# A change to a kernel

A Trainium2 kernel in raw Bass. Each change is traced through the code before it is run; then its result is given, and at the end why.

## The inputs

From the reference program:

~~~python
D_MODEL = 1024
BATCH = 1
SEQ = 256
DEPTH = 2
N_MIXERS = 2
ROPE_THETA = 500000.0
ROT_DIM = 16
Q_BLOCK = 128
NORM_EPS = 1e-6
NEG_INF = -1e30
DA_HEAD_DIM = 64
DA_V_DIM = 2 * DA_HEAD_DIM
DA_HEADS = D_MODEL // DA_V_DIM
NSA_HEAD_DIM = 64
NSA_HEADS = D_MODEL // NSA_HEAD_DIM
NSA_KV_GROUPS = 2
NSA_HEADS_PER_GROUP = NSA_HEADS // NSA_KV_GROUPS
NSA_CMP_BLOCK = 32
NSA_CMP_STRIDE = 16
NSA_CMP_HIDDEN = 4 * NSA_HEAD_DIM
NSA_SEL_BLOCK = 64
NSA_TOP_N = 16
NSA_WINDOW = 512
NSA_FORCE = 1e4
NSA_IN_DIM = NSA_HEADS * NSA_HEAD_DIM + 6 * NSA_KV_GROUPS * NSA_HEAD_DIM + 3 * NSA_HEADS
MOE_GROUPS = 4
MOE_EXPERTS_PER_GROUP = 8
MOE_EXPERTS = MOE_GROUPS * MOE_EXPERTS_PER_GROUP
MOE_TOP_K = 2
MOE_HIDDEN = D_MODEL // 4
GRID_W = 64
ROPE_THETA_2 = 10000.0
EPS = 1e-6
PLE_DIM = 256
MLA_HEADS = 8
MLA_Q_LORA = 256
MLA_KV_LORA = 128
MLA_NOPE = 64
MLA_ROPE = 32
MLA_V = 64
GLA_HEADS = 4
GLA_DK = 64
GLA_DV = 128
GLA_GATE_RANK = 16
GLA_GATE_NORM = 16.0
GLA_CHUNK = 64
def setup_inputs(seed=0):
    out = dict(first_inputs(seed))
    for name, value in second_inputs(seed + 1).items():
        if name != "x":
            out[name + "_2"] = value
    return out
def setup_inputs(seed=0):
    import zlib
    import numpy as np
    out = dict(_drawn_inputs(seed))
    spreads = {}
    factors = {'diff_lambda': 6.576,
     'diff_subln_g': 3.99,
     'nsa_cmp_pos': 8.0,
     'nsa_cmp_b1': 8.0,
     'moe_b_group': 8.0,
     'moe_b_expert': 6.658,
     'mla_q_norm_2': 8.0,
     'mla_kv_norm_2': 8.0,
     'gla_gate_w_fwd_2': 4.258,
     'gla_gate_b_fwd_2': 8.0,
     'gla_gate_w_bwd_2': 4.289,
     'gla_gate_b_bwd_2': 8.0,
     'gla_norm_2': 8.0,
     'gqa_q_norm_2': 8.0,
     'gqa_k_norm_2': 8.0,
     'ple_gate_b_2': 8.0}
    for name, (base, spread) in spreads.items():
        noise = np.random.default_rng([zlib.crc32(name.encode()), seed]).standard_normal(out[name].shape)
        drawn = base * np.exp(spread * noise) if base else spread * noise
        out[name] = __import__('jax').numpy.asarray(drawn.astype(out[name].dtype))
    for name, factor in factors.items():
        out[name] = (out[name] * factor).astype(out[name].dtype)
    return out
~~~

## The kernel

This version passes the check below. Parts that the changes do not touch are left out, as marked.

~~~python
import itertools
import math
from contextlib import ExitStack
import numpy as np
import concourse.bass as bass
from concourse import mybir
F32 = mybir.dt.float32
BF16 = mybir.dt.bfloat16
I32 = mybir.dt.int32
U32 = mybir.dt.uint32
ALU = mybir.AluOpType
ACT = mybir.ActivationFunctionType
AX = mybir.AxisListType.X
P = 128
T = 256
TT = T // P
D = 1024
C = D // P
# ... lines 19 to 21 left out
RING = 12
# ... lines 23 to 27 left out
NCMP = T // 16 - 1
E1, TOPK, E1_FF = 32, 2, 256
BLK = 32
E1_BLOCKS = (TOPK * T + E1 * (BLK - 1)) // BLK + 1
E1_GROUPS = E1_BLOCKS // 4
E1_FIXED = (0, 8, 16, 24)
E1_LATER = E1_GROUPS - 1
E1_PLACES = 4 * E1_LATER
# ... lines 36 to 50 stand in the diff
    return at
N_CONST = _layout()
N_FIRST = CONST["ones64"][0]
N_CST = CONST["eighth"][0]
# ... lines 55 to 61 left out
def shape_constants():
    c = np.zeros((P, N_CONST), np.float32)
    def put(name, a):
        at, n = CONST[name]
        c[:a.shape[0], at:at + n] = a
    def rotation(size, base, half, parts):
        r = np.zeros((P, P), np.float32)
        for b in range(base, parts, size):
            for i in range(half):
                r[b + half + i, b + i] = -1.0
                r[b + i, b + half + i] = 1.0
        return r
    i = np.arange(P)
    put("ident", np.eye(P, dtype=np.float32))
    put("ones", np.ones((P, P), np.float32))
    put("mean", np.full((P, P), 1.0 / D, np.float32))
    put("ones64", (i[:, None] // 64 == i[None, :] // 64).astype(np.float32))
    put("rot64", rotation(64, 0, 32, P))
    put("before", (i[:, None] < i[None, :]).astype(np.float32))
    same = i[:, None] // 64 == i[None, :] // 64
    put("tri_f", (same & (i[:, None] <= i[None, :])).astype(np.float32))
    put("tri_b", (same & (i[:, None] >= i[None, :])).astype(np.float32))
# ... lines 84 to 90 stand in the diff
    put("bump", np.broadcast_to(np.where(own < 0, BLK, 0).astype(np.float32), (P, E1)))
    put("first", np.broadcast_to(np.where(own < 0, -BLK, BLK * (E1_AWAY + own)).astype(np.float32), (P, E1)))
    put("spill", np.broadcast_to(np.where(own < 0, 0, -BLK - BLK * (E1_AWAY + own)).astype(np.float32), (P, E1)))
# ... lines 94 to 100 stand in the diff
        axis = rot_dim // 2
        inv = (np.float32(10000.0) ** (-np.arange(0, axis, 2, dtype=np.float32) / np.float32(axis))).astype(np.float32)
        ang = np.concatenate([row[:, None] * inv, col[:, None] * inv], axis=-1)
        return np.cos(ang).astype(np.float32).T, np.sin(ang).astype(np.float32).T
    cos, sin = axial(32)
    cm, sm = np.ones((96, T), np.float32), np.zeros((96, T), np.float32)
    cm[64:96], sm[64:96] = np.tile(cos, (2, 1)), np.concatenate([-sin, sin])
    put("cos_m", cm)
    put("sin_m", sm)
    cos, sin = axial(64)
    put("cos_g", np.tile(cos, (4, 1)))
    put("sin_g", np.tile(sin, (4, 1)))
    put("eighth", (np.arange(48)[None, :] - 16 == i[:, None] // 8).astype(np.float32))
    put("mod8", (np.arange(C)[None, :] == i[:, None] % 8).astype(np.float32))
    put("fold", (i[:, None] % 32 == np.arange(2 * NCMP)[None, :]).astype(np.float32))
    end = np.arange(NCMP) * 16 + 31
    put("cmp_ok", np.concatenate([(end[None, :] <= (i + P * tt)[:, None]) for tt in range(TT)], 1).astype(np.float32))
    put("cmp_bd", ((i[:, None] % 32 // 16 == np.arange(2)[None, :]) & (i[:, None] % 16 < NCMP)).astype(np.float32))
    inv = (np.float32(500000.0) ** (-np.arange(0, ROT_DIM, 2, dtype=np.float32) / np.float32(ROT_DIM))).astype(np.float32)
    turn = np.where(i % 64 < ROT_DIM // 2, -inv[i % 8], inv[i % 8])
    put("inv_freq", np.where(i % 64 < ROT_DIM, turn, 0.0).astype(np.float32)[:, None])
    return c
def program(nc, A, out):
    ctx = ExitStack()
    with ctx:
        sems = {}
        def S(name):
            if name not in sems:
                sems[name] = ctx.enter_context(nc.semaphore(name))
            return sems[name]
        def sb(name, shape, dt=F32):
            return ctx.enter_context(nc.sbuf_tensor(name, shape, dt))
        ps = ctx.enter_context(nc.psum_tensor("ps", [P, 8, 512], F32))
        ring = sb("ring", [P, RING, SLOT])
        cst = sb("cst", [P, N_CST])
        xT = sb("xT", [P, C, T])
# ... lines 137 to 145 stand in the diff
        cosd = sb("cosd", [P, 2, T])
        identb = sb("identb", [P, P], BF16)
        trib = sb("trib", [P, P], BF16)
        colsA = sb("colsA", [P, 3, P])
        rows1b = sb("rows1", [P, 1100])
        rows1 = rows1b[0:1, :]
        wrb = sb("wr", [P, 2 * C * 52])
        gwb = sb("gw", [P, 2, T])
        extra = sb("extra", [P, 1536])
        cpad = extra[:, 1280:1536].rearrange("p (k n) -> p k n", k=C)
        mod = sb("mod", [P, 2, 48])
        modA = sb("modA", [P, 5, C])
        st = sb("st", [P, T])
        pn = sb("pn", [P, 512])
        rtmp = sb("rtmp", [P, 512])
        mx = sb("mx", [P, 2, 16])
# ... lines 162 to 175 stand in the diff
        eighth, mod8 = chunk_places[:, 0:48], chunk_places[:, 48:56]
        turned1 = rows1b[:, 1024:1040].rearrange("p (a k) -> p a k", a=2)
        turned2 = rows1b[:, 1040:1072].rearrange("p (a l k) -> p a l k", a=2, l=2)
        eps_col = misc[:, 63:64]
        def K(name, parts=P):
            at, n = CONST[name]
            return cst[0:parts, at:at + n]
        ident = K("ident")
# ... lines 184 to 191 stand in the diff
        Yg = qT[:, 0:4, :].rearrange("p c t -> p (c t)")
        hid2, hidT2 = hid, pb[:, :, :].rearrange("p b n -> p (b n)").rearrange("p (c s) -> p c s", s=P)
        Yg2 = hid2
        def halves(x):
# ... lines 196 to 202 stand in the diff
                  [vt[:, 0:1024], vt[:, 1024:2048]],
                  [tiles(qT, 0, 4), tiles(qT, 4, 4)],
                  [tiles(hT, 0, 4), tiles(hT, 4, 4)],
                  [extra[:, 0:1536], cst[:, CONST["cos_g"][0]:CONST["cos_g"][0] + 512]],
                  [pb[:, :, :].rearrange("p b n -> p (b n)"), tiles(kT, 0, 4)],
                  [tiles(kT, 4, 4), sqb[:, :]]]
# ... lines 209 to 214 left out
        sq = kT[:, :, :].rearrange("p c t -> p (c t)")
        rowsA = qT[:, 0:2, :].rearrange("p c t -> p (c t)")[:, 0:3 * P].rearrange("p (a n) -> p a n", a=3)
        posi = yT[:, 2, :].bitcast(I32)
# ... lines 218 to 231 left out
        R1, at = {}, 0
# ... lines 233 to 409 left out
        for tt in range(TT):
# ... lines 411 to 561 left out
        def pn_columns(i, c, tt):
            first = next(b for b in pn_batch if i in b)[0] if i < 8 else 8
            at = 0
# ... lines 565 to 578 left out
        def step(kind, pairs, rows, first=True, last=True, out=None, scale=64 ** -0.5, coef=None, cmp=None):
# ... lines 580 to 599 left out
        for k, xs in st_span.items():
# ... lines 601 to 605 left out
        for k, xs in st_span.items():
# ... lines 607 to 636 left out
        at = [flat(qT)[:, 1024 * d:1024 * d + 1024].rearrange("p (a n) -> p a n", a=8) for d in range(2)]
        stt_ = [flat(kT)[:, 1024 * d:1024 * d + 1024].rearrange("p (c n v) -> p c n v", c=2, n=4) for d in range(2)]
        gE = [[vt[:, 0:512], vt[:, 512:1024], vt[:, 1024:1536]], [rt[:, 0:512], rt[:, 512:1024], scr[:, 0:512]]]
        kd = [v.rearrange("p (c t) -> p c t", c=2) for v in (vt[:, 1536:2048], scr[:, 512:1024])]
# ... lines 641 to 648 left out
        def rtv(first, n, parts=P, **kw):
            v = rt[0:parts, first:first + n]
            return v.rearrange("p (a n) -> p a n", **kw) if kw else v
        rt_lg = rtv(0, 72, a=TT)
        rt_g8, rt_m8, rt_oh4 = rtv(72, 16, a=TT), rtv(88, 16, a=TT), rtv(104, 8, a=TT)
        rt_le, rt_L = rtv(112, 64, a=TT), rtv(304, 64, a=TT)
# ... lines 655 to 676 stand in the diff
            for tt in range(TT):
                sp.dma_start(sq[:, 1024 * tt:1024 * tt + 1024], A["x"][0, P * tt:P * tt + P, :]).then_inc(S("x_in"), 16)
            def load(n, dst, src, wait=True):
                if n >= RING:
                    sp.wait_ge(S("slot_used"), n - RING + 1)
                sp.dma_start(dst, src).then_inc(S(f"slot{n % RING}"), 16)
# ... lines 683 to 720 left out
            def load_experts1(m):
# ... lines 722 to 724 left out
                def fixed(s):
                    n, (w, j) = n0 + s, divmod(s, 4)
                    sp.wait_ge(S("slot_used"), n - RING + 1)
                    sp.dma_start(ring[:, n % RING, :], srcs[w][m, E1_FIXED[j]]).then_inc(S(f"slot{n % RING}"), 16)
# ... lines 729 to 732 left out
                def routed(g, s, e, on):
                    n, w = n0 + 12 * g + s, s // 4
                    sp.wait_ge(S("slot_used"), n - RING + 1)
                    sp.dma_start(ring[:, n % RING, :], srcs[w][m, e], cond=on > 0).then_inc(S(f"slot{n % RING}"), 16)
                for s in range(12):
                    fixed(s)
                sp.wait_ge(S("ids_ready"), m + 1)
                for g in range(1, E1_GROUPS):
                    at = [block_at(g, j) for j in range(4)]
                    for s in range(12):
                        routed(g, s, *at[s % 4])
            def load_experts2(l):
# ... lines 745 to 756 left out
                def load_guests(gs):
                    for g in gs:
                        at = 0
                        for piece in guests[g]:
                            n = piece.shape[-1]
                            sp.dma_start(piece, rows(0, GUESTS[g])[:, at:at + n]).then_inc(S(f"guest{guest_batch(g)}"), 16)
# ... lines 763 to 781 left out
                sp.dma_start(hT[:, 0:2, :], A["p_2"][l, 0].rearrange("(a p) n -> p a n", p=P)).then_inc(S("p_in"), 16)
# ... lines 783 to 790 left out
                for half in range(2):
                    for s in range(44, 48):
                        n, cols = e2_slot[l, E2_GROUPS - 1, s], slice(1024 * half, 1024 * half + 1024)
                        if half == 0:
                            sp.wait_ge(S("slot_used"), n - RING + 1)
                        sp.dma_start(ring[:, n % RING, cols], rows(E2_GROUPS - 1, s)[:, cols])\
                            .then_inc(S(f"slot{n % RING}" if half else "first_halves"), 16)
# ... lines 798 to 824 left out
        def _(pe):
            mmul = nc.tensor.matmul
            def slot_in(n):
                pe.wait_ge(S(f"slot{n % RING}"), 16 * (n // RING + 1))
# ... lines 829 to 865 left out
            def pn_sums(b):
                for i in pn_batch[b]:
# ... lines 868 to 870 left out
                    for c in range(n // T):
                        for tt in range(TT):
                            for a in range(len(srcs)):
                                at = n * a + T * c + P * tt
# ... lines 875 to 877 left out
            def pn_spread(i):
# ... lines 879 to 882 left out
                for c in range(n // T):
                    for tt in range(TT):
                        for h in range(w):
                            at, m = pn_columns(i, c, tt).start + h, P // w
# ... lines 887 to 909 left out
            def norm(n):
                first = square_sum if n < 5 else mean_sum
# ... lines 912 to 939 left out
            def router_rows(m, bank, c0):
# ... lines 941 to 943 left out
                if m < 2:
                    mmul(ps[:, bank, c0:c0 + 36], K("ones", 1), rows1[0:1, RB0 + 36 * m:RB0 + 36 * m + 36],
                         start=False, stop=True)
                    for k in range(C):
                        r, at = 32 * (k // 2), 16 - 16 * (k % 2)
# ... lines 949 to 985 left out
            def ada_columns(xs, banks):
                pe.wait_ge(S("ada_evac"), 1 + xs[-1] + 1)
# ... lines 988 to 1015 left out
            def attention(name):
                xs = st_span[name]
# ... lines 1018 to 1102 left out
            def turn_heads(s):
# ... lines 1104 to 1106 left out
                for h, tt in itertools.product(range(2), range(TT)):
                    at = P * (2 * s + h)
                    last = tr(ps[:, 6 + s % 2, T * h + P * tt:T * h + P * tt + P], h_tok[:, tt, at:at + P])
                last.then_inc(S("pn_mm"), 1)
            def rank_of(sel, n, m):
                pe.wait_ge(S("sel_ready"), m + 1)
                mmul(ps[:, 5, 0:n], K("before"), sel[:, 0, :], start=True, stop=True)
                mmul(ps[:, 5, 64:64 + n], K("ones"), sel[:, 0, :], start=True, stop=False)
                return mmul(ps[:, 5, 64:64 + n], K("before"), sel[:, 1, :], start=False, stop=True)
            def route1(m):
                ada_part(ADA_FIRST + ADA_ROUTER[m], ps[:, 0, 0:T])
                idle_products(1, 4)
                sel = rt_sel(E1)
                pe.wait_ge(S("sel_ready"), m + 1)
                mmul(ps[0:32, 4, 320:321], sel[:, 0, :], K("ones")[:, 0:1], start=True, stop=False)
                mmul(ps[0:32, 4, 320:321], sel[:, 1, :], K("ones")[:, 0:1], start=False, stop=True)\
                    .then_inc(S("blocks_mm"), 1)
# ... lines 1124 to 1135 stand in the diff
            def route2(m):
                pe.wait_ge(S("aff_ready"), m - 1)
                for tt in range(TT):
                    last = tr(ps[0:E2, 5, 256 + P * tt:256 + P * tt + P], affL[:, 0, tt, 0:E2])
# ... lines 1140 to 1147 left out
            def gather():
                for k in range(C):
                    for tt in range(TT):
                        last = mmul(ps[:, 4 + k // 4, P * (k % 4):P * (k % 4) + P], h_tokk[:, tt, k, :],
# ... lines 1152 to 1154 left out
            def experts1(m):
                n0, ff, g0, x0 = slot_moe[m], E1_FF, E1_GROUPS * m, E1_HALVES * m
                def slot_of(g, s):
                    slot_in(n0 + 12 * g + s)
                    return ring[:, (n0 + 12 * g + s) % RING, :]
                def gather_first(half, bank):
                    for k in range(4 * half, 4 * half + 4):
                        for tt in range(TT):
                            last = mmul(ps[:, bank, P * (k % 4):P * (k % 4) + P], h_tokk[:, tt, k, :],
# ... lines 1164 to 1181 stand in the diff
                        w = [slot_of(g, 4 * a + j) for j in range(4)]
                        for k in range(C):
# ... lines 1184 to 1190 stand in the diff
                def scatter(g):
                    pe.wait_ge(S("e1_C"), g0 + g + 1)
                    for h in range(2):
                        pe.wait_ge(S(f"e1_Y{h}"), g0 + g + 1)
                        for c in range(4 * h, 4 * h + 4):
                            last = mmul(ps[:, 2 + c // 2, T * (c % 2):T * (c % 2) + T], Yg[:, P * c:P * c + P],
                                        Cgb[:, g % 2, :], start=(g == 0 and c % 2 == 0),
                                        stop=(g == E1_GROUPS - 1 and c % 2 == 1), skip_group_check=True)
                            if g == E1_GROUPS - 1 and c % 2:
                                last.then_inc(S("e1_y_mm"), 1)
                def hidden_T(g):
                    pe.wait_ge(S("e1_hid"), g0 + g + 1)
                    for c in range(2):
                        last = tr(ps[:, 6, P * c:P * c + P], hid[:, c:ff:2])
# ... lines 1205 to 1217 left out
                pe.wait_ge(S("e1_D"), E1_DISPATCHES * m + 1)
                gather_first(0, 0)
                gather_first(1, 6)
                for g in range(E1_GROUPS):
                    gate_up(g)
                    if g == 0:
                        pe.wait_ge(S("Lw_ready"), m + 1)
                        for a in range(4):
                            for tt in range(TT):
                                o0 = T * (a % 2) + P * tt
# ... lines 1228 to 1239 stand in the diff
                l = m - 2
                def slot_of(i, s):
                    if i == 0 and s in GUESTS:
# ... lines 1243 to 1247 left out
                    return halves(ring[:, e2_slot[l, i, s] % RING, :])
# ... lines 1249 to 1394 left out
            def gla_updates():
                await_need(pe, ("job", ev_gv[1]))
                pe.wait_ge(S("at_ready"), 2)
                for d in range(2):
                    for h in range(4):
                        c, half = h // 2, h % 2
# ... lines 1401 to 1446 left out
            mmul(ps[:, 7, 0:1], K("ones", 1), misc[0:1, 8:9], start=True, stop=True).then_inc(S("spread_mm"), 1)
# ... lines 1448 to 1543 left out
        def _(act):
            func = nc.scalar.activation
            chain = [0]
            def link(ins):
                chain[0] += 1
                ins.then_inc(S("act_chain"), 1)
                act.wait_ge(S("act_chain"), chain[0])
            def ada_row(x, bank):
                act.wait_ge(S("slot_used"), ada_slot(ADA_FIRST + x, 3) + 1)
                func(ada_rows[x], ps[:, bank, 0:T], ACT.Copy).then_inc(S("ada_evac"), 1)
# ... lines 1554 to 1620 left out
            def attention(name):
                xs = st_span[name]
# ... lines 1623 to 1684 left out
            def route1(m):
# ... lines 1686 to 1693 left out
                func(rt_c[:, 6:8], rt_c[:, 4:6], ACT.Exp).then_inc(S("e1_ready"), 1)
                tokens(m, 1)
                ada_row(ADA_ROUTER[m], 0)
            def route2(m):
                root(m)
                act.wait_ge(S("max_ready"), 2 * m + 2)
                for tt in range(TT):
                    last = func(affL[:, 0, tt, 0:E2], rt_lg[:, tt, 0:E2], ACT.Exp, bias=rt_c[:, tt:tt + 1],
                                accum_out=rt_c[:, 2 + tt:3 + tt])
# ... lines 1703 to 1705 left out
            def experts1(m):
                n0, ff, x0 = slot_moe[m], E1_FF, E1_HALVES * m
                def gathered_first(half, bank):
# ... lines 1709 to 1726 stand in the diff
                    act.wait_ge(S("slot_used"), n0 + 12 * g + 4)
                    func(sg[:, 0:ff], ps[:, 0, 0:ff], ACT.Silu).then_inc(S("e1_sg"), 1)
# ... lines 1729 to 1737 stand in the diff
            def experts2(m):
                l = m - 2
                def gathered(n):
                    for h in range(2):
                        act.wait_ge(S("xg_mm"), 2 * n - 1 + h)
                        for c in range(4):
                            by, add = gathered_gain(m, 4 * h + c)
                            last = func(xg[:, 4 * h + c, :], ps[:, 4 + h, P * c:P * c + P], ACT.Identity,
                                        scale=by, bias=add)
                        last.then_inc(S("xg_ready"), 1)
                gathered(E2_GROUPS * l + 1)
                for i in range(E2_GROUPS):
                    n = E2_GROUPS * l + i + 1
                    act.wait_ge(S("C_mm"), n)
                    func(Cg[:, :], ps[:, 6, 0:T], ACT.Copy).then_inc(S("C_ready"), 1)
                    if i == 1:
                        act.wait_ge(S("p_mm"), l + 1)
                        func(tiles(hT, 2, 2), ps[:, 7, :], ACT.Copy).then_inc(S("pT_ready"), 1)
# ... lines 1756 to 1764 left out
                    if final(l, i):
                        for which in range(2):
                            act.wait_ge(S("tail_mm"), which + 1)
                            func(tail_rows[which], psf(4, 2), ACT.Copy).then_inc(S("tail_rows"), 1)
                    act.wait_ge(S("slot_used"), e2_slot[l, i, 47] + 1)
                    for h in range(2):
                        func(Yg2[:, 512 * h:512 * h + 512], ps[:, 6 + h, :], ACT.Copy).then_inc(S(f"Y_ready{h}"), 1)
# ... lines 1772 to 1808 left out
            act.dma_start(posi, A["positions"].to_broadcast([P, T])).then_inc(S("others"), 16)
# ... lines 1810 to 1813 left out
            for a in range(4):
                func(pair_dst(xT, a), ps[:, a, :], ACT.Copy).then_inc(S("x_turned"), 1)
            squares(0)
            act.wait_ge(S("cols_mm"), 1)
            func(colsA[:, :, :].rearrange("p a n -> p (a n)"), ps[:, 4, 0:384], ACT.Copy).then_inc(S("cols_ready"), 1)
# ... lines 1819 to 1825 left out
            func(ada_rows01, ps[:, 0, :], ACT.Copy).then_inc(S("ada_evac"), 1)
# ... lines 1827 to 1836 left out
            for s in range(4):
                act.wait_ge(S("pn_mm"), s + 1)
                func(pair_dst(qT, s), ps[:, 6 + s % 2, :], ACT.Copy, scale=coef[:, 2:3]).then_inc(S("pn_sq"), 1)
# ... lines 1840 to 1856 left out
            func(vt[:, 0:512], ps[:, 7, :], ACT.Copy).then_inc(S("vt_ready"), 1)
            act.wait_ge(S("vt_mm"), 2)
            func(sc_rows.rearrange("p g t -> p (g t)"), ps[:, 6, :], ACT.Copy).then_inc(S("vt_ready"), 1)
# ... lines 1860 to 1905 left out
        def _(dve):
            V = nc.vector
            chain = [0]
            def link(ins):
                chain[0] += 1
                ins.then_inc(S("dve_chain"), 1)
                dve.wait_ge(S("dve_chain"), chain[0])
# ... lines 1913 to 2075 left out
            def attention(name, compress=None, weigh=None, turn=None):
                xs = st_span[name]
# ... lines 2078 to 2120 left out
            def route1(m):
# ... lines 2122 to 2129 left out
                V.tensor_scalar(rt_c[:, 0:2], rt_m8[:, :, 0], -1.0, None, ALU.mult).then_inc(S("max_ready"), 1)
# ... lines 2131 to 2138 left out
                lm = rt_le.rearrange("p a (g e) -> p a g e", g=4)
# ... lines 2140 to 2142 left out
                for tt in range(TT):
                    last = V.max(rt_m8[:, tt, :], rt_le[:, tt, :])
                link(last)
                for tt in range(TT):
                    last = V.max_index(i8[:, 1, tt, :], rt_m8[:, tt, :], rt_le[:, tt, :])
                V.tensor_tensor(rt_c[:, 4:6], rt_m8[:, :, 1], rt_m8[:, :, 0], ALU.subtract).then_inc(S("v10_ready"), 1)
                link(last)
                link(V.tensor_copy(rt_c[:, 10:14].rearrange("p (a t) -> p t a", a=2), i8[:, 1, :, 0:2]))
                link(V.tensor_tensor(rt_oh.rearrange("p b a n -> p (b a) n"),
                                     iota[:, 0:E1].rearrange("p (o n) -> p o n", o=1).to_broadcast([P, 4, E1]),
                                     rt_c[:, 10:14].rearrange("p (a o) -> p a o", o=1).to_broadcast([P, 4, E1]),
                                     ALU.is_equal))
                V.tensor_tensor(for_sel, rt_oh[:, 0, :, :], rt_oh[:, 1, :, :], ALU.add).then_inc(S("sel_ready"), 1)
                dve.wait_ge(S("blocks_mm"), 3 * m + 1)
# ... lines 2157 to 2170 stand in the diff
                over = rt_over.rearrange("p (o n) -> p o n", o=1).to_broadcast([P, TT, E1])
# ... lines 2172 to 2186 stand in the diff
                link(V.tensor_tensor(rt_new[:, 1:E1_PLACES], rt_count[:, 1:E1_PLACES], rt_count[:, 0:E1_PLACES - 1],
# ... lines 2188 to 2194 stand in the diff
                link(V.tensor_tensor(rt_c[:, 14:16], rt_c[:, 14:16], rt_c[:, 2:4], ALU.mult))
                link(V.reciprocal(Lw[:, 2, :], rt_c[:, 14:16]))
                V.tensor_tensor(Lw[:, 3, :], Lw[:, 2, :], rt_c[:, 6:8], ALU.mult).then_inc(S("Lw_ready"), 1)
# ... lines 2198 to 2202 left out
            def route2(m):
                deviation(m)
                logits(m)
                link(V.tensor_reduce(rt_c[:, 4:6], rt_lg[:, :, 0:E2], AX, ALU.max))
                V.tensor_scalar(rt_c[:, 0:2], rt_c[:, 4:6], -1.0, None, ALU.mult).then_inc(S("max_ready"), 1)
                dve.wait_ge(S("sum_ready"), 2 * m + 2)
                link(V.reciprocal(rt_c[:, 4:6], rt_c[:, 2:4]))
                for tt in range(TT):
                    last = V.tensor_scalar(affL[:, 0, tt, 0:E2], affL[:, 0, tt, 0:E2], rt_c[:, 4 + tt:5 + tt], None, ALU.mult)
# ... lines 2212 to 2217 left out
                V.tensor_scalar(rt_selT, rt_selT, 0.0, None, ALU.is_lt).then_inc(S("selT_ready"), 1)
                dve.wait_ge(S("sel_mm"), m - 1)
                sel = rt_sel(E2)
                V.tensor_copy(sel, ps[:, 5, 128:160].rearrange("p (a n) -> p a n", a=TT)).then_inc(S("sel_ready"), 1)
                dve.wait_ge(S("sel_ready"), m + 1)
# ... lines 2223 to 2238 stand in the diff
                                                  ALU.is_equal, ALU.add)
                last.then_inc(S("e1_D"), 1)
            def combine1(g):
                at = K("slot_col")[:, g:g + 1]
                link(V.scalar_tensor_tensor(rtmp[:, :], rows_of[:, 0, :], at, rows_of[:, 1, :], ALU.is_equal, ALU.mult))
                V.tensor_tensor(Cgb[:, g % 2, :], rtmp[:, 0:T], rtmp[:, T:2 * T], ALU.add).then_inc(S("e1_C"), 1)
# ... lines 2245 to 2250 stand in the diff
                    if (m, g) in LATE_ROUTER:
                        router_weights(LATE_ROUTER[m, g], 1, 256)
                    V.tensor_tensor(hid[:, 0:ff], sg[:, 0:ff], ps[:, 1, 0:ff], ALU.mult).then_inc(S("e1_hid"), 1)
                    dve.wait_ge(S("e1_hT_mm"), g0 + g + 1)
                    V.tensor_copy(hidT[:, 0:2, :].rearrange("p c s -> p (c s)"), ps[:, 6, 0:ff])\
                        .then_inc(S("e1_hidT"), 1)
                    if g == 0:
                        dve.wait_ge(S("lr_ready"), m + 1)
                        combine1(0)
# ... lines 2260 to 2268 stand in the diff
                    last = V.scalar_tensor_tensor(xT[:, c, :], ps[:, 2 + c // 2, T * (c % 2):T * (c % 2) + T],
                                                  mod[:, m, 40 + c:41 + c], xT[:, c, :], ALU.mult, ALU.add)
                    if c % 2:
                        last.then_inc(S("x_summed"), 1)
                dve.wait_ge(S("x_summed"), 4 * m + 4)
            def dispatch2(l, e):
                def blocks(x):
                    return x.rearrange("p (j s) -> p j s", j=4)
                def column(a, tt):
                    return affL[:, a, tt, e:e + 4].rearrange("p (j o) -> p j o", o=1).to_broadcast([P, 4, 32])
                io = iota[:, 1:33].rearrange("p (o s) -> p o s", o=1).to_broadcast([P, 4, 32])
                for tt in range(TT):
                    last = V.tensor_tensor(blocks(Dg[:, tt, :]), io, column(1, tt), ALU.is_equal)
                last.then_inc(S("D_ready"), 1)
                dve.wait_ge(S("D_ready"), E2_GROUPS * l + e // 4 + 1)
                for tt in range(TT):
                    last = V.tensor_tensor(blocks(DAg[:, tt, :]), blocks(Dg[:, tt, :]), column(0, tt), ALU.mult)
# ... lines 2286 to 2349 left out
            def gla_stage():
                for d in range(2):
                    dve.wait_ge(S("ln_ready"), d + 1)
                    V.scalar_tensor_tensor(la[d].rearrange("p a n -> p (a n)"), psf(4 + d), 0.0, lnb[d],
                                           ALU.min, ALU.subtract).then_inc(S("la_ready"), 1)
# ... lines 2355 to 2411 left out
            def spread_chunks(n):
                dve.wait_ge(S("late_params"), 16 * N_LATE)
                mask = mod8.rearrange("p (o j) -> p o j", o=1).to_broadcast([P, C, C])
                for a, v in enumerate((modA[:, n, :], mod[:, n // 2, 24 * (n % 2):24 * (n % 2) + 8])):
                    last = V.tensor_tensor(by_chunk[:, a, :, :], v.rearrange("p (k o) -> p k o", o=1)
                                           .to_broadcast([P, C, C]), mask, ALU.mult)
# ... lines 2418 to 2423 stand in the diff
            V.tensor_scalar(trib[:, :], K("before"), -NEG, None, ALU.mult)
            dve.wait_ge(S("others"), 32)
            lam = rows1[0:1, LAM0:LAM0 + 256].rearrange("p (a b d) -> p a b d", a=2, b=2)
            pr = rows1[0:1, 840:968].rearrange("p (a d) -> p a d", a=2)
            link(V.tensor_tensor(pr, lam[:, :, 0, :], lam[:, :, 1, :], ALU.mult))
            V.tensor_reduce(misc[0:1, 2:4], pr, AX, ALU.add).then_inc(S("lam_part"), 1)
# ... lines 2430 to 2498 left out
            link(V.tensor_scalar(rt[:, 400:430], K("cmp_ok"), NEG, -NEG, ALU.mult, ALU.add))
# ... lines 2500 to 2510 left out
            def mask_compressed():
# ... lines 2512 to 2517 left out
                V.tensor_tensor(PCf, PCf, rt[:, 440:472].rearrange("p (h o) -> p h o", o=1).to_broadcast([P, 32, NCMP]),
                                ALU.subtract).then_inc(S("sc_sub"), 1)
            def weigh_compressed():
# ... lines 2521 to 2530 left out
                V.tensor_tensor(PCf, PCf, rt[:, 480:512].rearrange("p (h o) -> p h o", o=1)
                                .to_broadcast([P, 32, NCMP]), ALU.mult).then_inc(S("pc_ready"), 1)
# ... lines 2533 to 2601 left out
~~~

## The check

Each version is built for the chip and then run in the instruction-level simulator with its race detector on. The run must end, and the outputs must be finite and agree with the reference within bounds. A version can fail by a data race, a semaphore race, a deadlock, NaN or inf, wrong values, a read of memory that it has not written, or a refusal by the build. The simulator fills memory that was never written with NaN and refuses most reads of bytes that still belong to an earlier tile.

## Change 1, to the kernel above

~~~diff
--- before.py
+++ after.py
@@ -36,15 +36,16 @@
 E1_AWAY = 64
 E2, E2_FF = 16, 1024
 E2_GROUPS = E2 // 4
-assert E1_BLOCKS % 4 == 0 and RING == 12
+PACKED = TOPK * T
+assert E1_BLOCKS % 4 == 0 and RING == 12 and E1_FIXED[0] == 0 and PACKED == 4 * P
 CONST = {}
 def _layout():
     at = 0
     for name, n in (("ident", P), ("ones", P), ("mean", P), ("before", P), ("inv_freq", 1),
-                    ("ones64", P), ("rot64", P), ("tri_b", P), ("iota", P), ("slots", 3 * P), ("tri_f", P),
-                    ("slot_col", E1_GROUPS), ("spill", E1), ("first", E1), ("bump", E1), ("limits", T // BLK), ("pair", E1_GROUPS // 2),
+                    ("ones64", P), ("rot64", P), ("iota", P), ("slots", P), ("tri_f", P), ("tri_b", P),
+                    ("slot_col", E1_GROUPS), ("spill", E1), ("first", E1), ("bump", E1), ("limits", T // BLK), ("step", 1),
+                    ("chunk", 4), ("fold", 2 * NCMP), ("cmp_ok", TT * NCMP), ("cmp_bd", 2),
                     ("cos_m", T), ("sin_m", T), ("cos_g", T), ("sin_g", T),
-                    ("fold", 2 * NCMP), ("cmp_ok", TT * NCMP), ("cmp_bd", 2),
                     ("eighth", 48), ("mod8", C)):
         CONST[name] = (at, n)
         at += n
@@ -84,7 +85,7 @@
     put("iota", np.broadcast_to(i.astype(np.float32), (P, P)))
     lane = BLK * E1_LATER * (i // BLK) + i % BLK
     fixed = BLK * (E1_AWAY + i // BLK) + i % BLK
-    put("slots", np.broadcast_to(np.concatenate([lane, lane + BLK, fixed]).astype(np.float32), (P, 3 * P)))
+    put("slots", np.broadcast_to(fixed.astype(np.float32), (P, P)))
     g = np.arange(E1_GROUPS)
     put("slot_col", np.where(g[None, :] == 0, fixed[:, None], lane[:, None] + BLK * (g[None, :] - 1)).astype(np.float32))
     own = np.array([E1_FIXED.index(e) if e in E1_FIXED else -1 for e in range(E1)])
@@ -94,7 +95,9 @@
     limits = np.broadcast_to((BLK * np.arange(T // BLK)).astype(np.float32), (E1, T // BLK)).copy()
     limits[list(E1_FIXED), 0] = 2 * T
     put("limits", limits)
-    put("pair", np.broadcast_to((2 * BLK * np.arange(E1_GROUPS // 2)).astype(np.float32), (P, E1_GROUPS // 2)))
+    put("chunk", np.broadcast_to((P * np.arange(4)).astype(np.float32), (P, 4)))
+    second = np.append(np.where(own < 0, 0, BLK), 0).astype(np.float32)
+    put("step", (second[1:] - second[:-1])[:, None])
     t = np.arange(T)
     def axial(rot_dim):
         row, col = (t // 64).astype(np.float32), (t % 64).astype(np.float32)
@@ -137,9 +140,10 @@
         hT = sb("hT", [P, C, T])
         qT = sb("qT", [P, C, T])
         kT = sb("kT", [P, C, T])
-        vt = sb("vt", [P, 2048])
+        both = sb("both", [P, 2 * 2048 + BLK])
+        vt = both[:, 0:2048]
+        yT = both[:, 2048:4096].rearrange("p (c t) -> p c t", c=C)
         oT = sb("oT", [P, C, T])
-        yT = sb("yT", [P, C, T])
         sqb = sb("sqb", [P, 1024])
         pb = sb("pb", [P, 2, 512])
         ptb = sb("ptb", [P, 2, 512])
@@ -162,14 +166,14 @@
         coef = sb("coef", [P, 8])
         gates = sb("gates", [P, TT, 48])
         rt = sb("rt", [P, 1100])
-        ids = sb("ids", [1, 2, E1_PLACES], I32)
+        ids = sb("ids", [1, 3, E1_PLACES], I32)
         Lw = sb("Lw", [P, 4, TT])
         affL = sb("affL", [P, 2, TT, E2 + 4])
         Dp = sb("Dp", [P, TT, 2 * P])
         Dg, DAg = Dp[:, :, 0:P], Dp[:, :, P:2 * P]
         Cgb = pn[:, :].rearrange("p (b t) -> p b t", b=2)
         Cg = Cgb[:, 0, :]
-        Lp = sb("Lp", [P, 2, TT, E1_GROUPS // 2])
+        Lp = sb("Lp", [P, 2, TT, 4])
         i8 = sb("i8", [P, 2, TT, 8], U32)
         misc = sb("misc", [P, 64])
         chunk_places = rows1b[:, 968:1024]
@@ -184,8 +188,10 @@
         iota = K("iota")
         h_tok = oT[:, :, :].rearrange("p c t -> p (c t)").rearrange("p (a d) -> p a d", a=TT)
         h_tokk = oT[:, :, :].rearrange("p c t -> p (c t)").rearrange("p (a k q) -> p a k q", a=TT, k=C)
-        xpair = [vt[:, :].rearrange("p (k s) -> p k s", k=C),
-                 yT[:, :, :].rearrange("p c t -> p (c t)").rearrange("p (k s) -> p k s", k=C)]
+        packed = both[:, 0:4096].rearrange("p (k s) -> p k s", k=C)
+        packed_from = bass.AP(packed.tensor, packed.offset, [list(packed.ap[0]), [PACKED, C], [1, PACKED + BLK]])
+        xblk = [hT[:, 4 * b:4 * b + 4, :].rearrange("p c t -> p (c t)").rearrange("p (k s) -> p k s", k=C) for b in range(2)]
+        Dk = [Dp[:, :, :], kT[:, 1:3, :]]
         rows_of = sqb[:, :].rearrange("p (a n) -> p a n", a=2)
         hid = kT[:, 0:4, :].rearrange("p c t -> p (c t)")
         hidT = kT[:, 4:8, :].rearrange("p c t -> p (c t)").rearrange("p (c s) -> p c s", s=P)
@@ -196,7 +202,8 @@
             return [x[:, 512 * a:512 * a + 512] for a in range(x.shape[-1] // 512)]
         def tiles(x, c0, n):
             return x[:, c0:c0 + n, :].rearrange("p c t -> p (c t)")
-        const4 = CONST["slots"][0], CONST["cos_m"][0]
+        const4 = CONST["slots"][0], CONST["slots"][0] + 512
+        assert const4[1] + 512 <= CONST["cos_g"][0]
         guests = [[tiles(yT, 0, 4), tiles(yT, 4, 4)],
                   [tiles(cosd, 0, 2), wrb[:, 0:512], rows1b[:, 0:1024]],
                   [tiles(gwb, 0, 2), rtmp[:, :]] + [cst[:, at:at + 512] for at in const4],
@@ -655,22 +662,18 @@
         rt_oh = rt[:, 176:304].rearrange("p (b a n) -> p b a n", b=2, a=TT)
         rt_c, rt_e, rt_t8 = rtv(432, 20), rtv(452, 8), rtv(460, 8, 32)
         rt_t8b = rtv(1072, 16)
-        rt_nblk, rt_nblkB, rt_base, rt_cmp = rtv(468, 1, 32), rtv(470, P, 32), rtv(600, 35), rtv(640, E1_PLACES, 32)
+        rt_nblk, rt_nblkB, rt_base, rt_cmp = rtv(468, 1, 32), rtv(470, P, 32), rtv(600, 67), rtv(916, E1_PLACES, 32)
+        rt_done, rt_end, rt_shift, rt_countB = rtv(304, E1_PLACES, 32), rtv(350, 1, 32), rtv(352, 1, 32), rtv(690, P, 32)
+        rt_ohat = rt[:, 690:818].rearrange("p (b a n) -> p b a n", b=2, a=TT)
         rt_rank, rt_over, rt_at = rtv(820, 64, a=TT), rtv(884, 32), rtv(980, 64, a=TT)
         rt_selT, rt_m8e = rtv(700, T, E2), rtv(960, 8, E2)
         rt_new, rt_count = rtv(700, E1_PLACES, 1), rtv(750, E1_PLACES, 1)
         def rt_sel(n):
             return rtv(368, TT * n, a=TT)
         D0 = st[:, :].rearrange("p (a n) -> p a n", a=TT)
-        E1_PAIRS = E1_GROUPS // 2
-        E1_HALVES = 2 + 2 * E1_PAIRS
-        E1_DISPATCHES = 1 + E1_PAIRS
+        E1_HALVES = 6
+        E1_DISPATCHES = 3
         LATE_ROUTER = {(0, 2): 2, (0, 4): 3}
-        def pair_slots(p):
-            return 2 * P if p < E1_PAIRS - 1 else P
-        def e1_gather_at(g):
-            p = (g + 1) // 2
-            return (p, (g + 1) % 2) if p < E1_PAIRS else None
         block = ctx.enter_context(nc.Block())
         @block.sync
         def _(sp):
@@ -1124,12 +1127,14 @@
                 rank_of(sel, E1, m).then_inc(S("rank_mm"), 1)
                 pe.wait_ge(S("blocks_ready"), 2 * m + 1)
                 mmul(ps[:, 4, 64:96], rt_nblkB, K("before")[0:32, 0:32], start=True, stop=True)
+                mmul(ps[:, 4, 99:131], rt_countB, K("before")[0:32, 0:32], start=True, stop=True)
                 mmul(ps[:, 4, 96:97], rt_nblkB, K("ones")[0:32, 0:1], start=True, stop=True)
                 mmul(ps[0:32, 4, 98:99], K("before")[0:32, 0:32], rt_nblk, start=True, stop=True)\
                     .then_inc(S("blocks_mm"), 1)
                 idle_products(1, 1)
                 pe.wait_ge(S("blocks_ready"), 2 * m + 2)
-                mmul(ps[0:1, 4, 256:256 + E1_PLACES], K("ones")[0:32, 0:1], rt_cmp, start=True, stop=True)\
+                mmul(ps[0:1, 4, 256:256 + E1_PLACES], K("ones")[0:32, 0:1], rt_cmp, start=True, stop=True)
+                mmul(ps[0:1, 4, 400:400 + E1_PLACES], rt_shift, rt_done, start=True, stop=True)\
                     .then_inc(S("blocks_mm"), 1)
                 ada_columns([ADA_ROUTER[m]], (5,))
                 idle_products(1, 5)
@@ -1164,18 +1169,16 @@
                                         D0[:, tt, :], start=(tt == 0), stop=(tt == 1))
                     last.then_inc(S("e1_xg_mm"), 1)
                 def gather_half(p, half, bank):
-                    if half == 0:
-                        pe.wait_ge(S("e1_D"), E1_DISPATCHES * m + p + 2)
-                    n = pair_slots(p)
                     for k in range(4 * half, 4 * half + 4):
                         for tt in range(TT):
-                            last = mmul(ps[:, bank + k % 4 // 2, T * (k % 2):T * (k % 2) + n], h_tokk[:, tt, k, :],
-                                        Dp[:, tt, 0:n], start=(tt == 0), stop=(tt == 1))
+                            last = mmul(ps[:, bank + k % 4 // 2, T * (k % 2):T * (k % 2) + T], h_tokk[:, tt, k, :],
+                                        Dk[p][:, tt, :], start=(tt == 0), stop=(tt == 1))
                     last.then_inc(S("e1_xg_mm"), 1)
                 def gate_up(g):
-                    xs = xpair[(g - 1) // 2 % 2 if g else 1]
-                    s0 = P * ((g - 1) % 2) if g else 0
-                    pe.wait_ge(S("e1_xg_ready"), x0 + (min(g + 3, E1_HALVES) if g else 1))
+                    if g:
+                        pe.wait_ge(S("e1_xs"), E1_LATER * m + g)
+                    else:
+                        pe.wait_ge(S("e1_xg_ready"), x0 + 1)
                     for a in range(2):
                         if a == 1 and (m, g) in LATE_ROUTER:
                             router_rows(LATE_ROUTER[m, g], 1, 256)
@@ -1184,7 +1187,7 @@
                             if g == 0 and a == 0 and k == 4:
                                 pe.wait_ge(S("e1_xg_ready"), x0 + 2)
                             for j in range(4):
-                                last = mmul(ps[32 * j:32 * j + 32, a, 0:ff], xs[:, k, s0 + 32 * j:s0 + 32 * j + 32],
+                                last = mmul(ps[32 * j:32 * j + 32, a, 0:ff], xblk[g % 2][:, k, 32 * j:32 * j + 32],
                                             w[j][:, ff * k:ff * k + ff], start=(k == 0), stop=(k == C - 1))
                                 if k == C - 1:
                                     last.then_inc(S("slot_used"), 1)
@@ -1228,12 +1231,18 @@
                                 last = mmul(ps[:, 2 + a // 2, o0:o0 + P], Lw[:, a, tt:tt + 1].to_broadcast([P, P]), ident,
                                             start=True, stop=True)
                         last.then_inc(S("lr_mm"), 1)
+                        pe.wait_ge(S("e1_D"), E1_DISPATCHES * m + 2)
                         gather_half(0, 0, 4)
                     if g:
                         scatter(g - 1)
                     hidden_T(g)
-                    if (at := e1_gather_at(g)) is not None:
-                        gather_half(*at, 0)
+                    if g == 0:
+                        gather_half(0, 1, 0)
+                        pe.wait_ge(S("e1_D"), E1_DISPATCHES * m + 3)
+                        pe.wait_ge(S("lr_ready"), m + 1)
+                        gather_half(1, 0, 2)
+                        pe.wait_ge(S("e1_xg_ready"), x0 + 3)
+                        gather_half(1, 1, 4)
                     down(g)
                 scatter(E1_GROUPS - 1)
             def experts2(m):
@@ -1709,18 +1718,23 @@
                     act.wait_ge(S("e1_xg_mm"), x0 + half + 1)
                     for c in range(4):
                         by, add = gathered_gain(m, 4 * half + c)
-                        last = func(xpair[1][:, 4 * half + c, 0:P], ps[:, bank, P * c:P * c + P],
+                        last = func(xblk[0][:, 4 * half + c, :], ps[:, bank, P * c:P * c + P],
                                     ACT.Identity, scale=by, bias=add)
                     last.then_inc(S("e1_xg_ready"), 1)
                 def gathered(p, half, bank):
                     act.wait_ge(S("e1_xg_mm"), x0 + 2 * p + half + 3)
-                    n = pair_slots(p)
                     for c in range(4):
                         k = 4 * half + c
                         by, add = gathered_gain(m, k)
-                        last = func(xpair[p % 2][:, k, 0:n], ps[:, bank + c // 2, T * (c % 2):T * (c % 2) + n],
+                        last = func(packed[:, k, T * p:T * p + T], ps[:, bank + c // 2, T * (c % 2):T * (c % 2) + T],
                                     ACT.Identity, scale=by, bias=add)
                     last.then_inc(S("e1_xg_ready"), 1)
+                def blocks(g):
+                    for j in range(4):
+                        q = E1_LATER * j + g - 1
+                        at = act.value_load(ids[0:1, 2, q:q + 1], min_val=0, max_val=PACKED)
+                        last = func(xblk[g % 2][:, :, 32 * j:32 * j + 32], packed_from[:, :, bass.ds(at, BLK)], ACT.Copy)
+                    last.then_inc(S("e1_xs"), 1)
                 gathered_first(0, 0)
                 gathered_first(1, 6)
                 for g in range(E1_GROUPS):
@@ -1729,9 +1743,12 @@
                     if g == 0:
                         act.wait_ge(S("lr_mm"), m + 1)
                         func(sqb[:, :], psf(2, 2), ACT.Copy).then_inc(S("lr_ready"), 1)
-                        gathered(0, 0, 4)
-                    if (at := e1_gather_at(g)) is not None:
-                        gathered(*at, 0)
+                        for p, half, bank in ((0, 0, 4), (0, 1, 0), (1, 0, 2), (1, 1, 4)):
+                            gathered(p, half, bank)
+                        act.wait_ge(S("e1_xg_ready"), x0 + E1_HALVES)
+                        act.wait_ge(S("ids_ready"), m + 1)
+                    if g + 1 < E1_GROUPS:
+                        blocks(g + 1)
                     act.wait_ge(S("slot_used"), n0 + 12 * g + 12)
                     for h in range(2):
                         func(Yg[:, 512 * h:512 * h + 512], ps[:, 6 + h, :], ACT.Copy).then_inc(S(f"e1_Y{h}"), 1)
@@ -2157,14 +2174,19 @@
                 link(V.tensor_copy(rt_c[0:32, 16:17], ps[0:32, 4, 320:321]))
                 link(V.tensor_scalar(rt_t8, K("limits", 32), rt_c[0:32, 16:17], None, ALU.is_lt))
                 link(V.tensor_reduce(rt_nblk, rt_t8, AX, ALU.add))
+                V.tensor_scalar(rt_countB, K("ones")[0:32, :], rt_c[0:32, 16:17], None, ALU.mult)
                 V.tensor_scalar(rt_nblkB, K("ones")[0:32, :], rt_nblk, None, ALU.mult).then_inc(S("blocks_ready"), 1)
+                link(V.scalar_tensor_tensor(rt_shift, rt_nblk, -float(BLK), rt_c[0:32, 16:17], ALU.mult, ALU.add))
+                link(V.tensor_tensor(rt_shift, rt_shift, K("step", 32), ALU.add))
                 dve.wait_ge(S("rank_mm"), m + 1)
                 link(V.tensor_tensor(rt_rank, ps[:, 5, 0:128].rearrange("p (a n) -> p a n", a=TT)[:, :, 0:E1],
                                      K("bump").rearrange("p (o n) -> p o n", o=1).to_broadcast([P, TT, E1]), ALU.add))
                 link(V.tensor_tensor(rt_at, rt_rank, K("first").rearrange("p (o n) -> p o n", o=1)
                                      .to_broadcast([P, TT, E1]), ALU.add))
                 dve.wait_ge(S("blocks_mm"), 3 * m + 2)
-                link(V.tensor_copy(rt_base, ps[:, 4, 64:99]))
+                link(V.tensor_copy(rt_base, ps[:, 4, 64:131]))
+                link(V.tensor_tensor(rt_end, rt_base[0:32, 34:35], rt_nblk, ALU.add))
+                V.tensor_scalar(rt_done, iota[0:32, 0:E1_PLACES], rt_end, None, ALU.is_ge)
                 V.tensor_scalar(rt_cmp, iota[0:32, 0:E1_PLACES], rt_base[0:32, 34:35], None, ALU.is_ge)\
                     .then_inc(S("blocks_ready"), 1)
                 link(V.scalar_tensor_tensor(rt_over, rt_base[:, 0:E1], float(BLK), K("spill"), ALU.mult, ALU.add))
@@ -2172,15 +2194,10 @@
                 link(V.scalar_tensor_tensor(rt_rank, rt_rank, float(BLK), over, ALU.is_ge, ALU.mult))
                 link(V.tensor_tensor(rt_at, rt_at, rt_rank, ALU.add))
                 for a in range(2):
-                    last = V.tensor_tensor(rt_oh[:, a, :, :], rt_oh[:, a, :, :], rt_at, ALU.mult)
+                    last = V.tensor_tensor(rt_ohat[:, a, :, :], rt_oh[:, a, :, :], rt_at, ALU.mult)
                 link(last)
-                link(V.tensor_reduce(Lw[:, 0:2, :], rt_oh, AX, ALU.add))
+                link(V.tensor_reduce(Lw[:, 0:2, :], rt_ohat, AX, ALU.add))
                 dispatch_first()
-                link(V.tensor_tensor(Lp[:, :, :, :].rearrange("p b a n -> p (b a) n"),
-                                     Lw[:, 0:2, :].rearrange("p b (a o) -> p (b a) o", o=1)
-                                     .to_broadcast([P, 2 * TT, E1_GROUPS // 2]),
-                                     K("pair").rearrange("p (o n) -> p o n", o=1)
-                                     .to_broadcast([P, 2 * TT, E1_GROUPS // 2]), ALU.subtract))
                 dve.wait_ge(S("blocks_mm"), 3 * m + 3)
                 V.tensor_scalar(ids[0:1, 0, :], ps[0:1, 4, 256:256 + E1_PLACES], -1.0, None, ALU.add)
                 link(V.tensor_copy(rt_count, ps[0:1, 4, 256:256 + E1_PLACES]))
@@ -2188,7 +2205,21 @@
                                      ALU.not_equal))
                 link(V.memset(rt_new[:, 0:E1_PLACES:E1_LATER], 1.0))
                 V.scalar_tensor_tensor(ids[0:1, 1, :], iota[0:1, 0:E1_PLACES], rt_base[0:1, 32:33], rt_new,
-                                       ALU.is_lt, ALU.mult).then_inc(S("ids_ready"), 1)
+                                       ALU.is_lt, ALU.mult)
+                link(V.scalar_tensor_tensor(rt_count, iota[0:1, 0:E1_PLACES], float(BLK), ps[0:1, 4, 400:400 + E1_PLACES],
+                                            ALU.mult, ALU.add))
+                V.tensor_scalar(ids[0:1, 2, :], rt_count, float(BLK), float(PACKED), ALU.add, ALU.min)\
+                    .then_inc(S("ids_ready"), 1)
+                link(V.tensor_tensor(rt_rank, ps[:, 5, 0:128].rearrange("p (a n) -> p a n", a=TT)[:, :, 0:E1],
+                                     rt_base[:, 35:67].rearrange("p (o n) -> p o n", o=1).to_broadcast([P, TT, E1]), ALU.add))
+                for a in range(2):
+                    last = V.tensor_tensor(rt_oh[:, a, :, :], rt_oh[:, a, :, :], rt_rank, ALU.mult)
+                link(last)
+                link(V.tensor_reduce(rt_e[:, 0:4].rearrange("p (b a) -> p b a", b=2), rt_oh, AX, ALU.add))
+                link(V.tensor_tensor(Lp[:, :, :, :].rearrange("p b a n -> p (b a) n"),
+                                     rt_e[:, 0:4].rearrange("p (b o) -> p b o", o=1).to_broadcast([P, 2 * TT, 4]),
+                                     K("chunk").rearrange("p (o n) -> p o n", o=1).to_broadcast([P, 2 * TT, 4]),
+                                     ALU.subtract))
                 dve.wait_ge(S("sum_ready"), 2 * m + 2)
                 dve.wait_ge(S("e1_ready"), m + 1)
                 link(V.tensor_scalar(rt_c[:, 14:16], rt_c[:, 6:8], 1.0, None, ALU.add))
@@ -2223,16 +2254,14 @@
                 dve.wait_ge(S("rank_mm"), m + 1)
                 rk = ps[:, 5, 0:128].rearrange("p (a n) -> p a n", a=TT)[:, :, 0:E2]
                 link(V.scalar_tensor_tensor(affL[:, 1, :, 0:E2], rk, 1.0, sel, ALU.add, ALU.mult))
-            def dispatch1(pair):
-                n = pair_slots(pair)
-                slots = K("slots")[:, 0:n]
-                for tt in range(TT):
-                    link(V.tensor_scalar(Dp[:, tt, 0:n], slots, Lp[:, 0, tt, pair:pair + 1], None, ALU.is_equal))
-                    last = V.scalar_tensor_tensor(Dp[:, tt, 0:n], slots, Lp[:, 1, tt, pair:pair + 1], Dp[:, tt, 0:n],
-                                                  ALU.is_equal, ALU.add)
+            def dispatch1(half):
+                for tt, c in itertools.product(range(TT), range(2)):
+                    d, n = Dk[half][:, tt, P * c:P * c + P], 2 * half + c
+                    link(V.tensor_scalar(d, iota, Lp[:, 0, tt, n:n + 1], None, ALU.is_equal))
+                    last = V.scalar_tensor_tensor(d, iota, Lp[:, 1, tt, n:n + 1], d, ALU.is_equal, ALU.add)
                 last.then_inc(S("e1_D"), 1)
             def dispatch_first():
-                fixed = K("slots")[:, 2 * P:3 * P]
+                fixed = K("slots")
                 for tt in range(TT):
                     link(V.tensor_scalar(D0[:, tt, :], fixed, Lw[:, 0, tt:tt + 1], None, ALU.is_equal))
                     last = V.scalar_tensor_tensor(D0[:, tt, :], fixed, Lw[:, 1, tt:tt + 1], D0[:, tt, :],
@@ -2245,6 +2274,7 @@
             def experts1(m):
                 n0, ff, g0, x0 = slot_moe[m], E1_FF, E1_GROUPS * m, E1_HALVES * m
                 dispatch1(0)
+                dispatch1(1)
                 for g in range(E1_GROUPS):
                     dve.wait_ge(S("e1_sg"), g0 + g + 1)
                     dve.wait_ge(S("slot_used"), n0 + 12 * g + 8)
@@ -2260,9 +2290,6 @@
                         dve.wait_ge(S("e1_C"), g0 + 1)
                     if g + 1 < E1_GROUPS:
                         combine1(g + 1)
-                    if g % 2 == 0 and g // 2 + 1 < E1_PAIRS:
-                        dve.wait_ge(S("e1_xg_mm"), x0 + g + 4)
-                        dispatch1(g // 2 + 1)
                 for c in range(C):
                     if c % 2 == 0:
                         dve.wait_ge(S("e1_y_mm"), 4 * m + c // 2 + 1)
@@ -2418,6 +2445,7 @@
                 last.then_inc(S("mod_ready"), 1)
             V.memset(affL[:, :, :, E2:E2 + 4], -1.0)
             V.memset(eps_col, EPS)
+            V.memset(both[:, 4096:4096 + BLK], 0.0)
             V.memset(cpad[:, :, :], 0.0).then_inc(S("zeroed"), 1)
             dve.wait_ge(S("consts"), 16)
             V.tensor_copy(identb[:, :], ident)
~~~

### Trace

1. Hunks in order.
- Constants: adds PACKED=512; the layout shrinks `slots` to 128 and adds `step`, `chunk`; `pair` goes.
- `both` [P,4128] replaces `vt` and `yT`.
- `ids` gains row 2; `Lp` gets 4 columns.
- Views `packed`, `packed_from`, `xblk` (hT), `Dk` (Dp, kT 1:3).
- `const4` moves.
- `rt` places: rt_base 600:667, rt_cmp 916:960, rt_done 304:348, rt_end 350, rt_shift 352, rt_countB and rt_ohat 690:818. E1_HALVES=6, E1_DISPATCHES=3.
- PE route1: new products to bank 4 at 99:131 and 400:444.
- PE experts1: all four half gathers in trip 0, banks 4-5, 0-1, 2-3, 4-5; semaphore e1_xs.
- ACT: fills `packed`, then `blocks(g)` copies at a loaded offset.
- DVE route1: shift, done, row 2 of ids, and a second read of bank 5.
- DVE experts1: both dispatches before the loop; one memset of the pad.

2. Sizes. E1_BLOCKS=(512+992)//32+1=48, so groups are 12, E1_LATER 11, E1_PLACES 44. `packed_from` ends at 7*512+544=4096+32=4128, exactly the width of `both`. With offset 512 and k=7, the read is of 4096:4128, written by `V.memset(both[:, 4096:4096 + BLK], 0.0)`. For k<7 the spill reads the next chunk's first columns, which are written. The bytes are therefore initialised. The memset stands before the `zeroed` increment and early in the DVE stream, long before routing.

3. Is the offset right? For place q the block start should be prefix(e)+32(q-base(e)), plus 32 if e is fixed. The code forms 32q plus, over experts with end<=q, count-32*nblk+step, plus 32. `step` telescopes to second[e]-second[0], and second[0]=32 because E1_FIXED[0]==0, so the added BLK cancels it. Check q=0 with expert 0 holding 40 tokens: limit 0 is 512, nblk=1, end=1, nothing done, offset 32: correct. Check q past the last block, all done: 32(q-total)+512-32+32>=512, and min gives 512. A real block starts at 511 at most, so the range 0..512 holds. The arithmetic is sound. Foreign rows in a block are finite and no token's combine slot names them.

4. Overlaps in `rt`. rt_ohat reuses rt_countB; it is written after the wait for blocks_mm 3m+2, raised by the third product after the one reading rt_countB, and matmuls complete in order. rt_new 700:744 and rt_count 750:794 are written after the linked reduce of rt_ohat. rt_cmp 916:960 misses rt_over (to 916) and rt_at (from 980). rt_done 304:348 takes rt_L's place; any uses of rt_L would be in lines left out.

5. Bank 4. Column 97 of the copy 64:131 was already inside the former 64:99. New 99:131 lies clear of 96:97 and 98:99, each group is a single matmul with start and stop, so clearing bits loses nothing. Row 400:444 is read before ids_ready and before dispatch1 raises e1_D, which gates the next bank-4 gather in experts1. New operands are one PSUM input per DVE instruction: legal.

6. Gathers in trip 0. gather_half(0,0,4) waits e1_D 3m+2 (D0 gives 3m+1, dispatch1(0) gives 3m+2). gather_half(0,1,0) writes banks 0 and 1 after hidden_T(0), whose e1_hid follows both the ACT read of bank 0 and the DVE read of bank 1. (1,0,2) writes 2-3 after lr_ready. (1,1,4) waits x0+3, raised after ACT emptied 4-5. The counts on e1_xg_mm are 2 first halves plus 4, matching x0+2p+half+3 up to x0+6. Nothing collides.

7. Blocks. Trip 0: ACT waits x0+6 and ids_ready, then blocks(1) writes xblk[1]; gate_up(1) waits e1_xs 11m+1. Trip 5: blocks(6) overwrites xblk[0], last read by gate_up(4), whose slot_used counts ACT has passed. Trip 11: no blocks(12); gate_up(11) waits 11m+11. scatter(0) overwrites banks 2-5 only after e1_Y0, which ACT raises after its gathered reads. hid uses kT tile 0 and hidT tile 4, clear of Dk[1] at tiles 1-2. Whether guest loads into hT or yT for experts2 start early depends on lines left out.

8. Now the second read of the ranks: `link(V.tensor_tensor(rt_rank, ps[:, 5, 0:128]...[:, :, 0:E1], rt_base[:, 35:67]...))`. Does anything write bank 5 before it? PE route1, right after raising the third blocks_mm, runs `ada_columns([ADA_ROUTER[m]], (5,))`, whose bank argument is 5. Formerly the only rank read was linked before DVE raised blocks_ready 2m+2, and PE waits for that before reaching ada_columns; that closed the pair. The new read follows `dve.wait_ge(S("blocks_mm"), 3 * m + 3)`, so it comes after the very increment that PE passes on its way to ada_columns.

9. Can another wait hold PE back? The printed one is `pe.wait_ge(S("ada_evac"), 1 + xs[-1] + 1)`. ACT raises it in ada_row(ADA_ROUTER[m], 0), after the Exp that raises e1_ready and after tokens(m,1). DVE's v10_ready, the input difference to that Exp, is raised long before the second rank read; DVE itself waits e1_ready only after it. Nothing printed on ACT waits for ids_ready here. Between blocks_mm 3m+3 and the read stand about eight small DVE instructions, most linked, so the windows can overlap.

10. Which columns does ada_columns write? The lines are left out. If inside 0:32 or 64:96, the ranks could be replaced and values would also be wrong. If elsewhere in the bank, TensorE writes while VectorE reads the same bank and quadrants, which the Trainium skill's PSUM page gives as a collision with error regardless of the columns. Either way the pair lacks order.

11. Weighing. Offset arithmetic, the padded view and e1 counts hold. The fault met first is in route1 for m=0: the late re-read of bank 5 against the adaLN column products, unordered by any printed wait. The forecast is a data race on PSUM bank 5; wrong values would be only a consequence. The remaining doubt is an unseen wait within ada_columns.

Verdict before the run: it fails with a data race (chance of passing: 17 in 100).

### Result

The version failed with a data race.

~~~text
PsumBankConflict: PSUM bank conflict (core 0): DVE READ(ps) and the earlier PE WRITE(ps) both use PSUM bank 5, partitions 0-31, and nothing orders them: the earlier instruction is PE instruction #749 and engine DVE is only synchronized with PE instructions through #747.
Prior Instruction I-5340 :  PE Matmult out=[dt.float32@ps_set+2688:[[4096, 128], [1, 128]]] in=[dt.float32@cst_set:[[2488, 128], [1, 128]], dt.float32@both_set+3456:[[4128, 128], [1, 128]]] start_tensor_calc=True stop_tensor_calc=True is_transpose=True tile_size=(128, 128) tile_position=(0, 0)  update:S[modT_mm]++1
Current Instruction I-15718 : DVE TensorTensor out=[dt.float32@rt_set+820:[[1100, 128], [1, 64]]] in=[dt.float32@ps_set+2560:[[4096, 128], [64, 2], [1, 32]], dt.float32@rt_set+635:[[1100, 128], [0, 2], [1, 32]]] op=AluOpType.add  update:S[dve_chain]++1
~~~

## Trying a fix

Step 8 found this pair: I-15718 is the late rank read (`ps_set+2560`, `rt_set+635`), and I-5340 writes bank 5 at `ps_set+2688`. The read must finish before `blocks_ready` `2m+2`; dead `rt_sel(E1)` holds its sums. The likely unordered reuse of `rt_e` also goes.

~~~diff
--- before.py
+++ after.py
@@ -2187,4 +2187,6 @@
                 link(V.tensor_copy(rt_base, ps[:, 4, 64:131]))
                 link(V.tensor_tensor(rt_end, rt_base[0:32, 34:35], rt_nblk, ALU.add))
+                link(V.tensor_tensor(rt_sel(E1), ps[:, 5, 0:128].rearrange("p (a n) -> p a n", a=TT)[:, :, 0:E1],
+                                     rt_base[:, 35:67].rearrange("p (o n) -> p o n", o=1).to_broadcast([P, TT, E1]), ALU.add))
                 V.tensor_scalar(rt_done, iota[0:32, 0:E1_PLACES], rt_end, None, ALU.is_ge)
                 V.tensor_scalar(rt_cmp, iota[0:32, 0:E1_PLACES], rt_base[0:32, 34:35], None, ALU.is_ge)\
@@ -2211,12 +2213,10 @@
                 V.tensor_scalar(ids[0:1, 2, :], rt_count, float(BLK), float(PACKED), ALU.add, ALU.min)\
                     .then_inc(S("ids_ready"), 1)
-                link(V.tensor_tensor(rt_rank, ps[:, 5, 0:128].rearrange("p (a n) -> p a n", a=TT)[:, :, 0:E1],
-                                     rt_base[:, 35:67].rearrange("p (o n) -> p o n", o=1).to_broadcast([P, TT, E1]), ALU.add))
                 for a in range(2):
-                    last = V.tensor_tensor(rt_oh[:, a, :, :], rt_oh[:, a, :, :], rt_rank, ALU.mult)
+                    last = V.tensor_tensor(rt_oh[:, a, :, :], rt_oh[:, a, :, :], rt_sel(E1), ALU.mult)
                 link(last)
-                link(V.tensor_reduce(rt_e[:, 0:4].rearrange("p (b a) -> p b a", b=2), rt_oh, AX, ALU.add))
+                link(V.tensor_reduce(rt_rank[:, 0, 0:4].rearrange("p (b a) -> p b a", b=2), rt_oh, AX, ALU.add))
                 link(V.tensor_tensor(Lp[:, :, :, :].rearrange("p b a n -> p (b a) n"),
-                                     rt_e[:, 0:4].rearrange("p (b o) -> p b o", o=1).to_broadcast([P, 2 * TT, 4]),
+                                     rt_rank[:, 0, 0:4].rearrange("p (b o) -> p b o", o=1).to_broadcast([P, 2 * TT, 4]),
                                      K("chunk").rearrange("p (o n) -> p o n", o=1).to_broadcast([P, 2 * TT, 4]),
                                      ALU.subtract))
~~~

The linked read now precedes `blocks_ready` `2m+2`, which PE awaits before `ada_columns`. `rt_sel(E1)` has 64 columns, and its PE readers end by `rank_mm`. The reduced sums go to dead `rt_rank` columns because `rt_e` is likely written by ACT before `sum_ready`, which DVE awaits later. No count or allocation changes. Left-out uses of `rt`, `hT`, `kT` or `both` may still hide a fault, but passing is more likely. Chance of passing: 69 in 100.

The patched version passed the check.

The run confirms that the earlier read removes the conflict and that no fault behind it shows; it was not run on a chip. The patch cures the fault and gives up no part of the change; the sum merely stands ahead of `blocks_ready` `2m+2`. The try's "must finish before `blocks_ready` `2m+2`" is too strong: a new increment after the late read, awaited by PE before `ada_columns`, would also order the pair; that was not run. Leaving `rt_e` guesses at left-out lines and was not tested alone, and that `rt_sel(E1)` is dead rests partly on them.

## Why change 1 failed

The deciding rule comes from the message and the Trainium skill's PSUM page: accesses by two engines to one bank and quadrant must be ordered, even at disjoint columns. Before the change the rank read preceded an increment that PE awaits ahead of `ada_columns`. On a chip an overlap in time raises `PSUM_COLLISION`, and the colliding read can return wrong ranks; not run.

The trace in hindsight. Steps 8 and 10 decided it: the late read of bank 5, the `(5,)` argument and the bank rule. One count is off. Step 4 says that `blocks_mm` 3m+2 is raised by the third product after the one reading `rt_countB`; it is the second, and the ordering claimed there still holds. The result settles step 10's doubt only for the named write: it takes columns 128:256, so it does not overwrite the ranks in 0:32 and 64:96. What PE instruction #748 writes is not shown, so whether the ranks could also be overwritten stays open. If the write is that of `ada_columns`, as is likely, no wait inside it closes the pair. Steps 9 and 10 rested partly on left-out lines, as did the remarks on `rt_L` and guest loads. Step 4 never tested the new use of `rt_e`, which the patched version moves to columns of `rt_rank`; whether that was a second hazard stays open.

To carry over. When a change adds or moves an access to a PSUM bank, find the other engines' accesses to that bank and check that a wait, on an existing increment or a new one, orders each pair. Compare banks and quadrants, not columns.
